# A change to a kernel

A Trainium2 kernel in Tile for eight cores. Each change is traced through the code before it is run; then its result is given, and at the end why.

## The inputs

From the reference program:

~~~python
D_MODEL = 1024
BATCH = 1
SEQ = 1024
DEPTH = 1
MIX_WIDTH = D_MODEL
GDN_WIDTH = MIX_WIDTH // 2
GDN_HEAD_DIM = 64
GDN_HEADS = GDN_WIDTH // GDN_HEAD_DIM
GDN_CHUNK = 64
CONV_K = 5
SGU_WIDTH = MIX_WIDTH - GDN_WIDTH
SGU_GROUPS = 4
SGU_GROUP_DIM = SGU_WIDTH // SGU_GROUPS
SGU_CHUNK = 128
FF_DIM = 4 * D_MODEL
EPS = 1e-6
SPLIT_SIZES = (GDN_WIDTH, GDN_WIDTH, GDN_WIDTH, GDN_WIDTH,
               GDN_HEADS, GDN_HEADS, GDN_HEADS, GDN_HEADS,
               SGU_WIDTH, SGU_WIDTH)
SPLIT_POINTS = tuple(int(s) for s in np.cumsum(SPLIT_SIZES)[:-1])
IN_COLS = sum(SPLIT_SIZES)
kernel_name = "hybrid_gdn_sgu_encoder_block"
_first_inputs = setup_float32
_narrow_inputs = setup_float32
~~~

## The kernel

This version passes the check below. Parts that the changes do not touch are left out, as marked.

~~~python
from contextlib import ExitStack
import numpy as np
import ml_dtypes
from concourse import bass, mybir
AF = mybir.ActivationFunctionType
ALU = mybir.AluOpType
AX = mybir.AxisListType
BF = mybir.dt.bfloat16
F32 = mybir.dt.float32
EPS = 1e-6
LEVELS = (1, 2, 4, 8, 16, 32)
def input_shard_spec():
# ... lines 13 to 19 left out
def _consts():
    i = np.arange(128)
    same = (i[:, None] // 64) == (i[None, :] // 64)
# ... lines 23 to 26 left out
    c = np.arange(64)[None, :]
    parts = {
# ... lines 29 to 32 left out
        "ones_bd": same,
        "uc0": pm <= c,
        "uc1": pm >= c,
        "mb0": np.where(c >= pm, 0.0, -1000.0),
        "mb1": np.where(c <= pm, 0.0, -1000.0),
        "i64": pm == c,
    }
    for b in LEVELS:
        for d in range(2):
            cc = np.array([x for x in range(64) if (x // b) % 2 == d])[None, :]
            parts["nm%d_%d" % (b, d)] = -1.0 * ((pm // (2 * b) == cc // (2 * b)) & ((pm // b) % 2 == 1 - d))
    off, cols, at = {}, [], 0
    for k, v in parts.items():
        v = np.asarray(v, dtype=np.float32)
        off[k] = (at, v.shape[1])
        cols.append(v)
        at += v.shape[1]
    early = [eq, i[:, None] == (i[None, :] + 64) % 128, (i[:, None] // 64) == np.arange(2)[None, :]]
    early = np.concatenate([np.asarray(v, dtype=np.float32) for v in early], axis=1)
    return np.concatenate(cols, axis=1).astype(ml_dtypes.bfloat16), off, early.astype(ml_dtypes.bfloat16)
def kernel(tc, ins, outs):
    nc = tc.nc
    carr, coff, iarr = _consts()
    cdram = nc.inline_tensor(carr, name="kconsts")
    idram = nc.inline_tensor(iarr, name="kident")
    x = ins["x"][0]
    w_in = ins["w_in"][0].rearrange("(k p) c -> p k c", p=128)
    ET = mybir.EngineType
    with ExitStack() as es:
        pool = es.enter_context(tc.sbuf_pool(name="sb", bufs=1))
        pp = es.enter_context(tc.psum_pool(name="ps", bufs=8))
# ... lines 64 to 74 stand in the diff
            return wpool.tile(shape, BF, name=name, tag="w")
        V, A, G, T = nc.vector, nc.scalar, nc.gpsimd, nc.tensor
        mm = T.matmul
        wg = S("wg", [128, 8, 256])
        wgate_all = S("wgate_all", [128, 8, 32])
        xT_ = [W("xT%d" % h, [128, 4, 1024]) for h in range(2)]
        def xT(k):
            return xT_[k // 4][:, k % 4, :]
        cst = S("cst", [128, carr.shape[1]])
        ident_t = S("ident", [128, 258])
        ident, swap, oneblk = ident_t[:, 0:128], ident_t[:, 128:256], ident_t[:, 256:258]
        nmr = S("nmr", [8, 128])
        rows = S("rows", [16, 128])
# ... lines 88 to 90 left out
        vg_bc = S("vg_bc", [128, 512])
        nfin_bc = S("nfin_bc", [128, 1024])
        xo = S("xo", [128, 1024])
        sgw = S("sgw", [128, 4, 128])
        w_sv = W("w_sv", [128, 8, 512])
        w_su = W("w_su", [128, 8, 512])
        w_out = [W("wout%d" % h, [128, 4, 1024]) for h in range(2)]
        w1 = [W("w1_%d" % f, [128, 8, 512]) for f in range(8)]
        def C(key):
            a, n = coff[key]
            return cst[:, a:a + n]
# ... lines 102 to 115 stand in the diff
        cw = ins["conv_w"][0]
        G.dma_start(out=cwr[:], in_=cw.rearrange("t (j c) -> t j c", j=3)[:, :, bass.ds(pid_g * 64, 64)])
        G.dma_start(out=wgate_all[:], in_=w_in[:, :, 2048:2080])
# ... lines 119 to 125 stand in the diff
        nc.sync.dma_start(out=rows[8:12, :], in_=ins["sgu_out_norm"][0])
        nc.sync.dma_start(out=rows[12:16, :], in_=ins["sgu_b"][0])
        nc.sync.dma_start(out=sgw[:], in_=ins["sgu_w"][0].rearrange("g t s -> t g s"))
        nc.sync.dma_start(out=gdn_bc[:], in_=ins["gdn_norm"][0:1, :].to_broadcast([128, 64]))
        nc.sync.dma_start(out=vg_bc[:], in_=ins["sgu_v_norm"][0:1].rearrange("a g c -> a (g c)").to_broadcast([128, 512]))
        for h in range(2):
            nc.sync.dma_start(out=w_out[h][:], in_=ins["w_out"][0].rearrange("(k p) c -> p k c", p=128)[:, 4 * h:4 * h + 4, :])
        for f in range(8):
            nc.sync.dma_start(out=w1[f][:], in_=ins["w_ff1"][0].rearrange("(k p) c -> p k c", p=128)[:, :, f * 512:(f + 1) * 512])
            if f == 3:
                nc.sync.dma_start(out=nfin_bc[:], in_=ins["norm_final"][:].unsqueeze(0).to_broadcast([128, 1024]))
        def bc8(ap, n=64):
            return ap.unsqueeze(1).to_broadcast([128, 8, n])
        def sc64(ap):
            return ap.unsqueeze(2).to_broadcast([128, 8, 64])
        epsb = S("epsb", [128, 1], F32)
        ones1 = S("ones1", [128, 1])
        onesm = S("onesm", [128, 128])
        V.memset(epsb[:], EPS)
        V.memset(ones1[:], 1.0)
        V.memset(onesm[:], 1.0)
        def warm(ps, n):
            for _ in range(n):
                mm(ps[:], lhsT=zz[:, 0:128], rhs=zz[:], start=True, stop=True)
        wps = PS([128, 512], name="warm")
        warm(wps, 6)
        nps = PS([128, 8], name="nps")
        nT = S("nT", [128, 8], F32)
        mm(nps[:], lhsT=nmr[:], rhs=ident[0:8, 0:8], start=True, stop=True)
        V.tensor_copy(nT[:], nps[:])
        warm(wps, 5)
        wgs = S("wgs", [128, 8, 256])
# ... lines 158 to 160 left out
        G.tensor_copy(wgate[:], wgate_all[:].rearrange("p k (g h) -> p k g h", h=8)[:, :, :, bass.ds(pid_g, 1)].rearrange("p k g h -> p k (g h)"))
        V.memset(sgn[:, 0:2], -1.0)
        V.memset(sgn[:, 2:4], 1.0)
        Q_, K_, V_, Z_ = range(4)
        ss_b = PS([128, 8], name="ss")
        gt_b = PS([128, 8, 4], name="gt")
        pj = [PS([128, 512], name="pj%d" % j) for j in range(4)]
        rT = S("rT", [128, 16], F32)
        cwT = S("cwT", [128, 3, 5], F32)
        cdiag = S("cdiag", [128, 3, 5, 128])
        xdiag = S("xdiag", [128, 3, 5, 128])
        xoT = S("xoT", [128, 8, 128])
        swT = S("swT", [128, 4, 128])
        xss = S("xss", [128, 1], F32)
        xr = S("xr", [128, 1], F32)
        ea = S("ea", [128, 2], F32)
        junk = S("junk", [128, 1024])
        mm(ss_b[:], lhsT=zz[:, 0:128], rhs=zz[:, 0:8], start=True, stop=False)
        mm(gt_b[:].rearrange("p a b -> p (a b)"), lhsT=zz[:, 0:128], rhs=zz[:, 0:32], start=True, stop=False)
        def gates(k):
            for t in range(8):
                mm(gt_b[:, t, :], lhsT=xT(k)[:, t * 128:(t + 1) * 128], rhs=wgate2[:, k, :], start=False, stop=False, skip_group_check=True)
        for k in range(8):
# ... lines 184 to 194 stand in the diff
                    for r in (0, 64):
                        mm(cps[r:r + 64, j, :], lhsT=cwr[:, j, :], rhs=ident[0:5, 0:5], start=True, stop=True)
                V.tensor_scalar(cwT[:], cps[:], 0.5, None, op0=ALU.mult)
                V.tensor_mul(wgate2[:], wgate[:], sgn[:].unsqueeze(1).to_broadcast([128, 8, 4]))
                V.tensor_mul(wgate2[:], wgate2[:], nT[:].unsqueeze(2).to_broadcast([128, 8, 4]))
            if k >= 3:
                gates(k - 3)
        for j in (K_, V_, Q_):
            for t in range(5):
# ... lines 204 to 210 stand in the diff
        mm(gt_b[:].rearrange("p a b -> p (a b)"), lhsT=zz[:, 0:128], rhs=zz[:, 0:32], start=False, stop=True)
        lnx = S("lnx", [128, 8], F32)
        rstd = S("rstd", [128, 8], F32)
        rstb = S("rstb", [128, 8])
        A.activation(ea[:], par[:, 0:2], AF.Exp)
        A.activation(lnx[:], ss_b[:], AF.Ln, bias=epsb[:], scale=1.0 / 1024)
        A.activation(rstb[:], lnx[:], AF.Exp, scale=-0.5)
        A.activation(rstd[:], lnx[:], AF.Exp, scale=-0.5)
        rb = S("rb", [128, 512])
        rbp = PS([128, 512], name="rbp")
        for t in range(4):
# ... lines 222 to 229 stand in the diff
        V.tensor_add(gy[:, :, 2:4], gy[:, :, 2:4], par[:, 2:4].unsqueeze(1).to_broadcast([128, 8, 2]))
        A.activation(ga[:], gy[:], AF.Abs)
        A.activation(ga[:], ga[:], AF.Exp, scale=-1.0)
        A.activation(ga[:], ga[:], AF.Ln, bias=1.0)
        A.preload_act_table_set("exp_and_others")
        xp = S("xp", [128, 4, 516])
        G.memset(xp[:, :, 0:2], 0.0)
        G.memset(xp[:, :, 514:516], 0.0)
        def xpm(j):
            V.tensor_mul(xp[:, j, 2:514], pj[j][:], rb[:])
        xpm(K_)
        sp = S("sp", [128, 8, 4], F32)
        V.scalar_tensor_tensor(sp[:], gy[:], 0.0, ga[:], op0=ALU.max, op1=ALU.add)
        gf = S("gf", [128, 4, 8], F32)
        ghi = S("ghi", [128, 4, 8])
        glo = S("glo", [128, 4, 8])
        for d in range(2):
            V.tensor_scalar(gf[:, d, :], sp[:, :, 2 + d], ea[:, d:d + 1], -1.0, op0=ALU.mult, op1=ALU.mult)
        V.tensor_scalar(gf[:, 2:4, :], sp[:, :, 0:2].rearrange("p t d -> p d t"), -1.0, None, op0=ALU.mult)
# ... lines 249 to 259 stand in the diff
            cp = PS([128, 512], name="cp%d" % j)
            for t in range(5):
                mm(cp[:], lhsT=cdiag[:, j, t, :], rhs=xp[:, j, t:t + 512], start=(t == 0), stop=(t == 4))
            for (t, n) in ((4, 2), (3, 1)):
                mm(cp[0:64, 512 - n:512], lhsT=xdiag[:, j, t, 0:64], rhs=xp[:, j, 2:2 + n], start=False, stop=True, skip_group_check=True)
            for (t, n) in ((0, 2), (1, 1)):
                mm(cp[64:128, 0:n], lhsT=xdiag[:, j, t, 64:128], rhs=xp[:, j, 514 - n:514], start=False, stop=True, skip_group_check=True)
            return cp
        def tanh(j, cp):
# ... lines 269 to 288 stand in the diff
            for t in range(4):
                mm(ssn[j][:, t, :], lhsT=sq[:, j, t * 128:(t + 1) * 128], rhs=oneblk, start=True, stop=True)
        def ss8(j):
            return ssn[j][:].rearrange("p t h -> p h t")
        def v8(ap):
            return ap.rearrange("p (h t) -> p h t", h=2)
        def gram(src):
            dst = [PS([128, 4, 64], name="gram") for _ in range(2)]
            for t in range(4):
                for (h, r) in ((0, 0), (1, 64), (0, 64), (1, 0)):
# ... lines 299 to 324 stand in the diff
        MT = S("MT", [128, 2, 8, 64])
        for d in range(2):
# ... lines 327 to 334 stand in the diff
            for n, j in enumerate((a, b)):
                for t in range(4):
                    T.transpose(tp[:, n, t, :], act[:, j, t * 128:(t + 1) * 128], ident)
            return tp
        def untok(eng, tp, n, j):
            src = tp[:, n].rearrange("p t (h c) -> p t h c", h=2)
            dst = tok[:, j].rearrange("p (h t) c -> p t h c", h=2)
            (eng.tensor_copy if eng is V else eng.copy)(dst, src)
        quads = [(p, r) for p in range(8) for r in (0, 64)]
        Xs = [S("xs%d" % d, [128, 8, 64]) for d in range(2)]
        Ts = [S("ts%d" % d, [128, 8, 64]) for d in range(2)]
        E = {}
        for d in range(2):
            G.tensor_copy(Xs[d][:], bc8(i64))
            G.tensor_copy(Ts[d][:], bc8(i64))
        for b in LEVELS:
# ... lines 351 to 390 stand in the diff
        kg = [S("kg%d" % d, [128, 8, 64]) for d in range(2)]
        kd = [S("kd%d" % d, [128, 8, 64]) for d in range(2)]
        dq = [S("dq%d" % d, [128, 8, 64]) for d in range(2)]
# ... lines 394 to 408 stand in the diff
                G.tensor_mul(dq[d][:], bc8(i64), sc64(ecum[:, d, 0, :]))
            G.tensor_mul(sq[:, Q_], act[:, Q_], act[:, Q_])
            G.tensor_mul(zg[:], z_tok, bc8(gdn_bc[:]))
        def half(ap, b, which):
            return ap.rearrange("p (g two b) -> p g two b", two=2, b=b)[:, :, which, :]
        def half8(ap, b, which):
            return ap.rearrange("p t (g two b) -> p (t g) two b", two=2, b=b)[:, :, which, :]
        def sgu_proj(dst, w, ks):
            for k in ks:
                mm(dst[:], lhsT=xoT[:, k, :], rhs=w[:, k, :], start=(k == 0), stop=(k == 7))
        def level(b):
            last = b == LEVELS[-1]
            mx = []
            for d in range(2):
                ps = PS([128, 8, 32], name="mx%d" % d)
                for (p, r) in quads:
                    mm(ps[r:r + 64, p, :], lhsT=MT[r:r + 64, d, p, :], rhs=half(Xs[d][r:r + 64, p, :], b, d), start=True, stop=True)
                mx.append(ps)
            for d in range(2):
                V.tensor_mul(E[b, d][:].rearrange("p t (g two b) -> p t g two b", two=2, b=b)[:, :, :, d, :],
                             mx[d][:].rearrange("p t (g b) -> p t g b", b=b),
                             C("nm%d_%d" % (b, d)).rearrange("p (g b) -> p g b", b=b).unsqueeze(1).to_broadcast([128, 8, 32 // b, b]))
            yield
            for d in range(2):
                if not last:
                    for (p, r) in quads:
                        mm(half(XP[d][r:r + 64, p, :], b, d), lhsT=Ts[d][r:r + 64, p, :], rhs=half(E[b, d][r:r + 64, p, :], b, d), start=False, stop=True, skip_group_check=True)
                for (p, r) in quads:
                    mm(half(TP[d][r:r + 64, p, :], b, 1 - d), lhsT=E[b, d][r:r + 64, p, :], rhs=half(Ts[d][r:r + 64, p, :], b, 1 - d), start=False, stop=True, skip_group_check=True)
                if not last:
                    A.copy(half8(Xs[d][:], b, d), half8(XP[d][:], b, d))
                if d == 0:
                    A.copy(half8(Ts[d][:], b, 1 - d), half8(TP[d][:], b, 1 - d))
# ... lines 442 to 465 stand in the diff
                ps = PS([128, 4, 128])
                for p4 in range(4):
                    p = hh * 4 + p4
                    for (o, rhs) in ((0, vn), (64, kg[d])):
                        for r in (0, 64):
                            mm(ps[r:r + 64, p4, o:o + 64], lhsT=Ts[d][r:r + 64, p, :], rhs=rhs[r:r + 64, p, :], start=True, stop=True)
                if hh == 0:
# ... lines 473 to 478 stand in the diff
            return uw[r:r + 64, d, p, 64:128]
        PT = S("PT", [128, 2, 8, 64])
        PN = S("PN", [128, 8, 64])
        QQ = S("QQ", [128, 2, 8, 64])
        WQ = S("WQ", [128, 2, 8, 64])
        p1 = [PS([128, 8, 64]) for _ in range(2)]
        pn = PS([128, 8, 64])
        for p in range(8):
            for d in range(2):
                for hh in range(2):
                    o, r = d * 64, ((hh + d) % 2) * 64
                    h = r // 64
                    mm(p1[h][o:o + 64, p, :], lhsT=i64[r:r + 64, :], rhs=dg[d][r:r + 64, p, :], start=True, stop=False)
                    mm(p1[h][o:o + 64, p, :], lhsT=NW(d, p, r), rhs=kd[d][r:r + 64, p, :], start=False, stop=True)
            for d in range(2):
                o = r = d * 64
                mm(pn[o:o + 64, p, :], lhsT=i64[r:r + 64, :], rhs=dg[d][r:r + 64, p, :], start=True, stop=False)
                mm(pn[o:o + 64, p, :], lhsT=kd[d][r:r + 64, p, :], rhs=NW(d, p, r), start=False, stop=True)
        A.copy(PN[:], pn[:])
        V.tensor_copy(PT[:, 0], p1[0][:])
        A.copy(PT[:, 1], p1[1][:])
        p2 = [PS([128, 8, 64]) for _ in range(2)]
        for p in range(8):
            for d in range(2):
                for hh in range(2):
                    o, r = d * 64, ((hh + d) % 2) * 64
# ... lines 505 to 513 stand in the diff
                mm(b1[o:o + 64, p, :], lhsT=PN[o:o + 64, p, :], rhs=PT[o:o + 64, e, p, :], start=True, stop=True)
        for p in range(8):
            for d in range(2):
                o, e = d * 64, 1 - d
                mm(b2[o:o + 64, p, :], lhsT=PT[o:o + 64, e, p, :], rhs=QQ[o:o + 64, d, p, :], start=True, stop=False)
# ... lines 519 to 584 stand in the diff
                mm(op[h * 64:h * 64 + 64, p, :], lhsT=WQ[:, h, p, :], rhs=ST[:, p, :], start=False, stop=True, skip_group_check=True)
        osq = S("osq", [128, 8, 64], F32)
        osb = S("osb", [128, 8, 64])
        sso = S("sso", [128, 8], F32)
        for h in range(2):
            A.activation(osq[:, 4 * h:4 * h + 4, :], op[:, 4 * h:4 * h + 4, :], AF.Square)
            V.tensor_reduce(sso[:, 4 * h:4 * h + 4], osq[:, 4 * h:4 * h + 4, :], axis=AX.X, op=ALU.add)
        ms = S("ms", [128, 8], F32)
# ... lines 593 to 599 stand in the diff
        A.activation(fl[:], fl[:], AF.Exp, scale=-0.5, bias=ln64[:, 1:2])
        V.tensor_mul(y[:], y1[:], sc64(fl[:]))
        yt = S("yt", [128, 8, 64])
        with tc.collective(replica_groups=[list(range(8))], shared_outs=[yt[:]], sems=1) as cc:
# ... lines 604 to 646 stand in the diff
        for f in range(8):
            V.tensor_copy(w2[f][0:1, 0, 0:1], yt[0:1, 0, 0:1])
            nc.sync.dma_start(out=w2[f][:], in_=ins["w_ff2"][0].rearrange("(k p) c -> p k c", p=128)[:, 4 * f:4 * f + 4, :])
# ... lines 650 to 657 stand in the diff
                    tp = PS([128, 4, 128], BF)
                    for k in range(4):
                        T.transpose(tp[:, k, :], x2b[:, (4 * n + k) * 128:(4 * n + k + 1) * 128], ident)
                    V.tensor_mul(hT[:, 4 * n:4 * n + 4, :], tp[:], rT[:, 4 * n:4 * n + 4].unsqueeze(2).to_broadcast([128, 4, 128]))
                x2 = S("x2", [128, 1024], F32)
                for n in range(2):
                    V.tensor_add(x2[:, n * 512:(n + 1) * 512], xw[n][:], xo[:, n * 512:(n + 1) * 512])
        x2s = S("x2s", [128, 3], F32)
        junk2 = S("junk2", [128, 1024])
        hr = S("hr", [128, 1], F32)
        for n in range(2):
            A.activation(junk2[:, n * 512:(n + 1) * 512], x2[:, n * 512:(n + 1) * 512], AF.Square, accum_out=x2s[:, n:n + 1])
        V.tensor_add(x2s[:, 2:3], x2s[:, 0:1], x2s[:, 1:2])
        A.activation(hr[:], x2s[:, 2:3], AF.Ln, scale=1.0 / 1024, bias=epsb[:])
        A.activation(hr[:], hr[:], AF.Exp, scale=-1.0)
        ffT = S("ffT", [128, 32, 128])
        for f4 in range(8):
            ps = PS([128, 4, 128])
            for j in range(4):
                for k in range(8):
                    mm(ps[:, j, :], lhsT=w1[f4][:, k, j * 128:(j + 1) * 128], rhs=hT[:, k, :], start=(k == 0), stop=(k == 7))
            rl = R("rl", [128, 4, 128])
            A.activation(rl[:], ps[:], AF.Relu)
            V.tensor_mul(ffT[:, f4 * 4:f4 * 4 + 4, :], rl[:], rl[:])
        ys = [PS([128, 512]) for _ in range(2)]
        for f in range(32):
            for n in range(2):
                mm(ys[n][:], lhsT=ffT[:, f, :], rhs=w2[f // 4][:, f % 4, n * 512:(n + 1) * 512], start=(f == 0), stop=(f == 31))
        x3 = S("x3", [128, 1024], F32)
        for n in range(2):
            V.scalar_tensor_tensor(x3[:, n * 512:(n + 1) * 512], ys[n][:], hr[:, 0:1], x2[:, n * 512:(n + 1) * 512], op0=ALU.mult, op1=ALU.add)
        x3s = S("x3s", [128, 3], F32)
        for n in range(2):
            A.activation(junk2[:, n * 512:(n + 1) * 512], x3[:, n * 512:(n + 1) * 512], AF.Square, accum_out=x3s[:, n:n + 1])
        V.tensor_add(x3s[:, 2:3], x3s[:, 0:1], x3s[:, 1:2])
# ... lines 693 to 699 stand in the diff
        for h, ob in enumerate((oall, oal2)):
            with tc.collective(replica_groups=[list(range(8))], shared_outs=[ob[:]], sems=1) as cc:
                (recv,) = cc.sems
                inc = cc.remote_dma_broadcast_einops(ob[:], ot[:, h * 512:(h + 1) * 512], remote_sem=recv, repeat="R p f -> S p R f")
                cc.wait_inc(recv, inc, acquire=[ob[:]])
            nc.sync.dma_start(out=outs[0][0].rearrange("(r p) d -> p r d", p=128)[:, :, h * 512:(h + 1) * 512], in_=ob[:])
~~~

## The check

Each version is built for the chip and then run in the instruction-level simulator with its race detector on. The run must end, and the outputs must be finite and agree with the reference within bounds. A version can fail by a data race, a semaphore race, a deadlock, NaN or inf, wrong values, a read of memory that it has not written, or a refusal by the build. The simulator fills memory that was never written with NaN and refuses most reads of bytes that still belong to an earlier tile. Tile gives a tile its slot at its first write; tiles of one tag take their slots in the order in which the code first writes them, while other ready work may be reordered; a deadlock over slots is found when the kernel is built. The race detector takes semaphore waits and drains, with what follows from them, as order. Queue order serves between TensorE's matmuls and transposes, except in the row-tile case below; on another engine it does not order a compute instruction's write after an earlier compute instruction's read, whatever the distance. It also counts as data races, when nothing orders them, two engines on one PSUM bank and 32-partition quadrant, reads included; two matmuls from different row tiles of one tiling mode into one bank and quadrant; and two Pool instructions in which different Q7 cores both read or both write the same 16 partitions, the cores being counted from each operand's start partition. A wait on an engine's compute instruction covers its earlier compute instructions. Most reads of SBUF or PSUM bytes last written under another tensor's name are refused, padding included.

## Change 1, to the kernel above

~~~diff
--- before.py
+++ after.py
@@ -64,11 +64,11 @@
         rpool = es.enter_context(tc.sbuf_pool(name="rot", bufs=2))
         wpool = es.enter_context(tc.sbuf_pool(name="wpool", bufs=11))
         es.enter_context(tc.manual_schedule(engines={ET.PE, ET.Activation, ET.DVE, ET.SP}))
-        OFF = {"ot": "th2", "osq": "th0", "sj": "th3", "WQ": "cdiag", "QQ": "xdiag", "PT": "wgs", "mixT": "th1", "vnr": "dr0", "gn": "dr1", "gated": "junk", "junk2": "junk", "hT": "act", "ffT": "u1", "wg": "u1", "xp": "u2", "x2": "u2", "x2b": "tok", "x3": "uw2", "uw": "uw2"}
+        OFF = {"osq": "th0", "sj": "th3", "svr": "th1", "svg": "dr1", "WQ": "cdiag", "QQ": "xdiag", "PT": "wgs", "mixT": "th2", "vnr": "dr0", "gn": "xs0", "gated": "junk", "junk2": "junk", "hT": "act", "ffT": "u1", "wg": "u1", "xp": "u2", "x2": "u2", "x2b": "tok", "x3": "uw2", "uw": "uw2"}
         def S(name, shape, dt=BF):
             return pool.tile(shape, dt, name=name, tag=OFF.get(name, name))
         def R(name, shape, dt=BF):
-            return rpool.tile(shape, dt, name=name, tag=name)
+            return rpool.tile(shape, dt, name=name, tag={"rl": "xsq", "ot": "xsum"}.get(name, name))
         def PS(shape, dt=F32, name="ps"):
             return pp.tile(shape, dt, name=name, tag="ps")
         def W(name, shape):
@@ -102,14 +102,17 @@
         i64 = C("i64")
         for k in range(8):
             nc.sync.dma_start_transpose(out=xT(k), in_=x[:, k * 128:(k + 1) * 128])
-        pid_s = nc.sync.partition_id()
-        nc.scalar.dma_start(out=nmr[:], in_=ins["norm_mix"][0].rearrange("(k p) -> k p", p=128))
-        nc.scalar.dma_start(out=ident_t[:], in_=idram[:, :])
+            if k == 4:
+                pid_s = nc.sync.partition_id()
+                nc.sync.dma_start(out=xo[:], in_=x[bass.ds(pid_s * 128, 128), :])
         pid_a = nc.scalar.partition_id()
         pid_g = nc.gpsimd.partition_id()
         w_head = w_in[:, :, 0:2048].rearrange("p k (j c) -> p k j c", j=4)[:, :, :, bass.ds(pid_a * 64, 64)]
         for k in range(8):
             nc.scalar.dma_start(out=wg[:, k, :].rearrange("p (j c) -> p j c", j=4), in_=w_head[:, k])
+            if k == 0:
+                nc.scalar.dma_start(out=nmr[:], in_=ins["norm_mix"][0].rearrange("(k p) -> k p", p=128))
+                nc.scalar.dma_start(out=ident_t[:], in_=idram[:, :])
         A.preload_act_table_set("natural_log_exp_and_others")
         zz = S("zz", [128, 512])
         V.memset(zz[:], 0.0)
@@ -119,7 +122,6 @@
         for j, nm in enumerate(("a_log_fwd", "a_log_bwd", "dt_bias_fwd", "dt_bias_bwd")):
             G.dma_start(out=par[:, j:j + 1], in_=ins[nm][0:1, 0:1].to_broadcast([128, 1]))
         nc.sync.dma_start(out=cst[:], in_=cdram[:, :])
-        nc.sync.dma_start(out=xo[:], in_=x[bass.ds(pid_s * 128, 128), :])
         nc.sync.dma_start(out=w_sv[:], in_=w_in[:, :, 2592:3104])
         nc.sync.dma_start(out=w_su[:], in_=w_in[:, :, 2080:2592])
         nc.sync.dma_start(out=rows[0:8, :], in_=ins["norm_ffn"][0].rearrange("(k p) -> k p", p=128))
@@ -184,11 +186,24 @@
             V.tensor_scalar(wgs[:, k, :], wg[:, k, :], nT[:, k:k + 1], None, op0=ALU.mult)
             xsq = R("xsq", [128, 1024])
             V.tensor_mul(xsq[:], xT(k), xT(k))
+            if k % 4:
+                xs = R("xsum", [128, 1024])
+                V.tensor_add(xs[:], xsum[:], xsq[:])
+                xsum = xs
+            else:
+                xsum = xsq
             for j in (K_, V_, Q_, Z_):
                 for h in range(2):
                     mm(pj[j][h * 64:h * 64 + 64, :], lhsT=wgs[:, k, j * 64:(j + 1) * 64], rhs=xT(k)[:, h * 512:(h + 1) * 512], start=(k == 0), stop=(k == 7))
-            for t in range(8):
-                mm(ss_b[:, t:t + 1], lhsT=xsq[:, t * 128:(t + 1) * 128], rhs=ones1[:], start=False, stop=False, skip_group_check=True)
+            if k % 4 == 3:
+                for t in range(8):
+                    mm(ss_b[:, t:t + 1], lhsT=xsum[:, t * 128:(t + 1) * 128], rhs=ones1[:], start=False, stop=False, skip_group_check=True)
+            if k == 7:
+                mm(ss_b[:], lhsT=zz[:, 0:128], rhs=zz[:, 0:8], start=False, stop=True)
+            if k == 6:
+                tpx = PS([128, 8, 128], BF, name="tpx")
+                for kk in range(8):
+                    T.transpose(tpx[:, kk, :], xo[:, kk * 128:(kk + 1) * 128], ident)
             if k == 2:
                 cps = PS([128, 3, 5], name="cps")
                 for j in range(3):
@@ -204,7 +219,7 @@
                 A.mul(cdiag[:, j, t, :], ident, cwT[:, j, t:t + 1])
             for t, lo in ((4, 0), (3, 0), (0, 64), (1, 64)):
                 A.mul(xdiag[:, j, t, lo:lo + 64], swap[:, lo:lo + 64], cwT[:, j, t:t + 1])
-        mm(ss_b[:], lhsT=zz[:, 0:128], rhs=zz[:, 0:8], start=False, stop=True)
+        V.tensor_mul(xoT[:], tpx[:], nT[:].unsqueeze(2).to_broadcast([128, 8, 128]))
         gates(5)
         gates(6)
         gates(7)
@@ -222,8 +237,9 @@
             for h in range(2):
                 mm(rbp[h * 64:h * 64 + 64, t * 128:(t + 1) * 128], lhsT=rstb[:, h * 4 + t:h * 4 + t + 1].to_broadcast([128, 64]), rhs=ident, start=True, stop=True)
         A.copy(rb[:], rbp[:])
-        wps = PS([128, 512], name="warm")
-        warm(wps, 5)
+        svp = PS([128, 512], name="svp")
+        for k in range(8):
+            mm(svp[:], lhsT=xoT[:, k, :], rhs=w_sv[:, k, :], start=(k == 0), stop=(k == 7))
         gy = S("gy", [128, 8, 4], F32)
         ga = S("ga", [128, 8, 4], F32)
         V.tensor_mul(gy[:], gt_b[:], rstd[:].unsqueeze(2).to_broadcast([128, 8, 4]))
@@ -249,11 +265,9 @@
         V.tensor_copy(ghi[:], gf[:])
         V.tensor_sub(glo[:], gf[:], ghi[:])
         dr = [S("dr%d" % d, [128, 8, 64]) for d in range(2)]
+        xpm(V_)
         V.tensor_mul(dr[0][:], bc8(C("uc0")), sc64(ghi[:, 0, :]))
         G.tensor_mul(dr[1][:], bc8(C("uc1")), sc64(ghi[:, 1, :]))
-        xpm(V_)
-        xpm(Q_)
-        xpm(Z_)
         act = S("act", [128, 4, 512])
         th = [S("th%d" % j, [128, 512], F32) for j in range(4)]
         def conv(j):
@@ -269,20 +283,6 @@
             A.activation(th[j][:], cp[:], AF.Tanh)
         def silu(j, cp):
             V.scalar_tensor_tensor(act[:, j, :], th[j][:], 1.0, cp[:], op0=ALU.add, op1=ALU.mult)
-        cpk = conv(K_)
-        cum = PS([128, 2, 3, 8], name="cum")
-        for d in range(2):
-            for n, key in enumerate(("ui%d" % d, "ls%d" % d, "ones_bd")):
-                mm(cum[:, d, n, :], lhsT=C(key), rhs=ghi[:, d, :], start=True, stop=False)
-                mm(cum[:, d, n, :], lhsT=C(key), rhs=glo[:, d, :], start=False, stop=True)
-        ecum = S("ecum", [128, 2, 3, 8], F32)
-        gam = S("gam", [128, 2, 8, 64])
-        beta = S("beta", [128, 2, 8], F32)
-        tanh(K_, cpk)
-        silu(K_, cpk)
-        cpv = conv(V_)
-        sq = S("sq", [128, 2, 512])
-        V.tensor_mul(sq[:, K_], act[:, K_], act[:, K_])
         ssn = {}
         def sumsq(j):
             ssn[j] = PS([128, 4, 2], name="ssn")
@@ -299,26 +299,40 @@
                     c0 = t * 128 + r
                     mm(dst[h][r:r + 64, t, :], lhsT=act[h * 64:h * 64 + 64, K_, c0:c0 + 64], rhs=act[h * 64:h * 64 + 64, src, c0:c0 + 64], start=True, stop=True)
             return dst
-        gg = gram(K_)
-        sumsq(K_)
+        cpk = conv(K_)
+        tanh(K_, cpk)
+        silu(K_, cpk)
+        sq = S("sq", [128, 2, 512])
+        V.tensor_mul(sq[:, K_], act[:, K_], act[:, K_])
+        ecum = S("ecum", [128, 2, 3, 8], F32)
+        gam = S("gam", [128, 2, 8, 64])
+        beta = S("beta", [128, 2, 8], F32)
+        dps = []
         for d in range(2):
             dp = PS([128, 8, 64], name="dp%d" % d)
             mm(dp[:], lhsT=ident, rhs=bc8(C("mb%d" % d)), start=True, stop=False)
             mm(dp[:], lhsT=ident, rhs=sc64(ghi[:, 2 + d, :]), start=False, stop=False)
             mm(dp[:], lhsT=ident, rhs=sc64(glo[:, 2 + d, :]), start=False, stop=False)
             mm(dp[:], lhsT=C("ls%d" % d), rhs=dr[d][:], start=False, stop=True)
+            if d == 0:
+                gg = gram(K_)
+                sumsq(K_)
             A.activation(gam[:, d], dp[:], AF.Exp)
-        tanh(V_, cpv)
-        cpq = conv(Q_)
-        tanh(Q_, cpq)
-        A.activation(th[Z_][:], xp[:, Z_, 2:514], AF.Tanh, scale=0.5)
+        cum = PS([128, 2, 3, 8], name="cum")
+        for d in range(2):
+            for n, key in enumerate(("ui%d" % d, "ls%d" % d, "ones_bd")):
+                mm(cum[:, d, n, :], lhsT=C(key), rhs=ghi[:, d, :], start=True, stop=False)
+                mm(cum[:, d, n, :], lhsT=C(key), rhs=glo[:, d, :], start=False, stop=True)
         A.activation(ecum[:], cum[:], AF.Exp)
         A.activation(beta[:], gf[:, 2:4, :], AF.Exp)
-        A.preload_act_table_set("natural_log_exp_and_others")
+        svr = S("svr", [128, 512], F32)
+        A.copy(svr[:], svp[:])
         rk = S("rk", [128, 8], F32)
         ske = S("ske", [128, 8], F32)
         V.tensor_scalar(v8(ske[:]), ss8(K_), EPS, None, op0=ALU.add)
         V.reciprocal(rk[:], ske[:])
+        kn = S("kn", [128, 8], F32)
+        lns = S("lns", [128, 2, 8], F32)
         G1 = S("G1", [128, 8, 64])
         for h in range(2):
             V.tensor_mul(G1[:, 4 * h:4 * h + 4], gg[h][:], rk[:, 4 * h:4 * h + 4].unsqueeze(2).to_broadcast([128, 4, 64]))
@@ -327,8 +341,8 @@
             V.tensor_mul(MT[:, d], gam[:, d], G1[:])
         lam = S("lam", [128, 2, 8], F32)
         V.tensor_mul(lam[:], beta[:], rk[:].unsqueeze(1).to_broadcast([128, 2, 8]))
-        G.tensor_mul(th[Z_][:], th[Z_][:], xp[:, Z_, 2:514])
-        G.tensor_add(act[:, Z_], th[Z_][:], xp[:, Z_, 2:514])
+        xpm(Q_)
+        xpm(Z_)
         tok = S("tok", [128, 4, 8, 64])
         def totok(a, b):
             tp = PS([128, 2, 4, 128], BF, name="tp")
@@ -351,40 +365,42 @@
             for d in range(2):
                 E[b, d] = S("E%d_%d" % (b, d), [128, 8, 64])
                 G.memset(E[b, d][:], 0.0)
-        kn = S("kn", [128, 8], F32)
-        lns = S("lns", [128, 2, 8], F32)
         kqs = S("kqs", [128, 8, 64])
         q_tok, z_tok, k_tok, v_tok = tok[:, Q_], tok[:, Z_], tok[:, K_], tok[:, V_]
-        A.activation(v8(lns[:, K_, :]), ss8(K_), AF.Ln, bias=epsb[:])
-        A.activation(kn[:], lns[:, K_, :], AF.Exp, scale=0.5)
         XP = [PS([128, 8, 64], name="XP%d" % d) for d in range(2)]
         TP = [PS([128, 8, 64], name="TP%d" % d) for d in range(2)]
         for d in range(2):
             mm(XP[d][:], lhsT=ident, rhs=bc8(i64), start=True, stop=True)
             mm(TP[d][:], lhsT=ident, rhs=bc8(i64), start=True, stop=True)
-        def side0():
-            silu(V_, cpv)
-            silu(Q_, cpq)
-        def side1():
+        cps2 = {}
+        def do_conv(j):
+            cps2[j] = conv(j)
+            tanh(j, cps2[j])
+        def do_silu(j):
+            silu(j, cps2[j])
+        def do_z():
+            A.activation(th[Z_][:], xp[:, Z_, 2:514], AF.Tanh, scale=0.5)
+            G.tensor_mul(th[Z_][:], th[Z_][:], xp[:, Z_, 2:514])
+            G.tensor_add(act[:, Z_], th[Z_][:], xp[:, Z_, 2:514])
+        def do_lns():
+            A.preload_act_table_set("natural_log_exp_and_others")
+            A.activation(lns[:, K_, :], ske[:], AF.Ln)
+            A.activation(kn[:], lns[:, K_, :], AF.Exp, scale=0.5)
+            A.activation(junk[:], xo[:], AF.Square, accum_out=xss[:])
+            A.activation(xr[:], xss[:], AF.Ln, scale=1.0 / 1024, bias=epsb[:])
+            A.activation(xr[:], xr[:], AF.Exp, scale=-0.5)
+        def tok_kv():
             tkv = totok(K_, V_)
             untok(V, tkv, 0, K_)
             untok(A, tkv, 1, V_)
-        def side2():
+        def gram_q():
             kq = gram(Q_)
             for h in range(2):
                 A.copy(kqs[:, 4 * h:4 * h + 4], kq[h][:])
-        def side3():
+        def tok_qz():
             tqz = totok(Q_, Z_)
             untok(A, tqz, 0, Q_)
             untok(A, tqz, 1, Z_)
-        def side4():
-            tp = PS([128, 8, 128], BF, name="tp")
-            for kk in range(8):
-                T.transpose(tp[:, kk, :], xo[:, kk * 128:(kk + 1) * 128], ident)
-            V.tensor_mul(xoT[:], tp[:], nT[:].unsqueeze(2).to_broadcast([128, 8, 128]))
-            A.activation(junk[:], xo[:], AF.Square, accum_out=xss[:])
-            A.activation(xr[:], xss[:], AF.Ln, scale=1.0 / 1024, bias=epsb[:])
-            A.activation(xr[:], xr[:], AF.Exp, scale=-0.5)
         vn = S("vn", [128, 8, 64])
         nec = S("nec", [128, 2, 8], F32)
         dl = S("dl", [128, 2, 8], F32)
@@ -394,15 +410,17 @@
         dg = [S("dg%d" % d, [128, 8, 64]) for d in range(2)]
         atT = S("atT", [128, 2, 8, 64])
         zg = S("zg", [128, 8, 64])
-        def chunk_operands():
-            G.tensor_scalar(nec[:], ecum[:, :, 0, :], -1.0, None, op0=ALU.mult)
-            G.tensor_mul(dl[:], ecum[:, :, 1, :], lam[:])
+        G.tensor_scalar(nec[:], ecum[:, :, 0, :], -1.0, None, op0=ALU.mult)
+        G.tensor_mul(dl[:], ecum[:, :, 1, :], lam[:])
+        for d in range(2):
+            G.tensor_mul(dg[d][:], bc8(i64), sc64(ecum[:, d, 2, :]))
+        def operands1():
+            for d in range(2):
+                G.tensor_mul(kg[d][:], k_tok, sc64(nec[:, d, :]))
             G.tensor_mul(vn[:], v_tok, sc64(kn[:]))
             for d in range(2):
-                G.tensor_mul(kg[d][:], k_tok, sc64(nec[:, d, :]))
-            for d in range(2):
                 G.tensor_mul(kd[d][:], k_tok, sc64(dl[:, d, :]))
-                G.tensor_mul(dg[d][:], bc8(i64), sc64(ecum[:, d, 2, :]))
+        def operands2():
             G.tensor_mul(kqs[:], kqs[:], sc64(rk[:]))
             for d in range(2):
                 G.tensor_mul(atT[:, d], gam[:, d], kqs[:])
@@ -442,24 +460,21 @@
                 else:
                     V.tensor_copy(half8(Ts[d][:], b, 1 - d), half8(TP[d][:], b, 1 - d))
             yield
-        fill = {}
-        fill[1] = ([side0], [side1])
-        fill[2] = ([side2], [side3])
-        fill[4] = ([side4], [])
-        fill[8] = ([lambda: sgu_proj(svp, w_sv, range(0, 4))], [lambda: sgu_proj(svp, w_sv, range(4, 6))])
-        fill[16] = ([lambda: sgu_proj(svp, w_sv, range(6, 8)), lambda: sgu_proj(sup, w_su, range(0, 2))], [lambda: sgu_proj(sup, w_su, range(2, 4))])
-        fill[32] = ([lambda: sgu_proj(sup, w_su, range(4, 6))], [lambda: sgu_proj(sup, w_su, range(6, 8))])
+        fill = {
+            1: ([lambda: do_conv(V_)], []),
+            2: ([lambda: do_silu(V_), lambda: do_conv(Q_)], [do_z]),
+            4: ([lambda: do_silu(Q_), tok_kv], [do_lns, operands1]),
+            8: ([gram_q], [tok_qz]),
+            16: ([], []),
+            32: ([], []),
+        }
         for b in LEVELS:
-            if b == 8:
-                svp = PS([128, 512], name="svp")
-                sup = PS([128, 512], name="sup")
-            if b == 4:
-                chunk_operands()
             g = level(b)
             for part in range(2):
                 next(g)
                 for fn in fill[b][part]:
                     fn()
+        operands2()
         uw = S("uw", [128, 2, 8, 128])
         for d in range(2):
             for hh in range(2):
@@ -473,6 +488,8 @@
                     V.tensor_copy(uw[:, d, 0:4, :], ps[:])
                 else:
                     A.copy(uw[:, d, 4:8, :], ps[:])
+        sup = PS([128, 512], name="sup")
+        sgu_proj(sup, w_su, range(4))
         def U(d, p, r):
             return uw[r:r + 64, d, p, 0:64]
         def NW(d, p, r):
@@ -505,9 +522,17 @@
                     mm(p2[r // 64][o:o + 64, p, :], lhsT=kd[d][r:r + 64, p, :], rhs=U(d, p, r), start=True, stop=True)
         V.tensor_copy(QQ[:, 0], p2[0][:])
         A.copy(QQ[:, 1], p2[1][:])
+        p3 = [PS([128, 8, 64], name="p3") for _ in range(2)]
+        for p in range(8):
+            for d in range(2):
+                for hh in range(2):
+                    o, r = d * 64, ((hh + d) % 2) * 64
+                    h = r // 64
+                    mm(p3[h][o:o + 64, p, :], lhsT=q_tok[r:r + 64, p, :], rhs=dq[d][r:r + 64, p, :], start=True, stop=False)
+                    mm(p3[h][o:o + 64, p, :], lhsT=NW(d, p, r), rhs=atT[r:r + 64, d, p, :], start=False, stop=True)
         P2 = S("P2", [128, 8, 64])
         Q2 = S("Q2", [128, 8, 64])
-        b1, b2 = PS([128, 8, 64]), PS([128, 8, 64])
+        b1, b2 = PS([128, 8, 64], name="b1"), PS([128, 8, 64], name="b2")
         for p in range(8):
             for d in range(2):
                 o, e = d * 64, 1 - d
@@ -519,66 +544,70 @@
                 mm(b2[o:o + 64, p, :], lhsT=i64[o:o + 64, :], rhs=QQ[o:o + 64, e, p, :], start=False, stop=True)
         A.copy(P2[:], b1[:])
         V.tensor_copy(Q2[:], b2[:])
+        A.copy(WQ[:, 0], p3[0][:])
+        A.copy(WQ[:, 1], p3[1][:])
         ST = S("ST", [128, 8, 64])
         G.memset(ST[0:64, 0, :], 0.0)
         G.memset(ST[64:128, 7, :], 0.0)
         su = S("su", [128, 4, 128])
         sv = S("sv", [128, 4, 128])
-        op = PS([128, 8, 64])
-        p3 = [PS([128, 8, 64]) for _ in range(2)]
-        w2p = PS([128, 8, 64])
+        vss = S("vss", [128, 2, 4], F32)
+        vr = S("vr", [128, 2, 4], F32)
+        s2 = S("s2", [128, 8], F32)
+        ln64 = S("ln64", [128, 2], F32)
+        G.memset(ln64[:, 0:1], -float(np.log(64.0)))
+        G.memset(ln64[:, 1:2], -0.5 * float(np.log(64.0)) - float(np.log(2.0)))
         def scan(s):
             pf, pb = s, 7 - s
-            ps = PS([128, 64])
+            ps = PS([128, 64], name="scan")
             mm(ps[0:64, :], lhsT=P2[0:64, pf, :], rhs=ST[0:64, pf, :], start=True, stop=True)
             mm(ps[64:128, :], lhsT=P2[64:128, pb, :], rhs=ST[64:128, pb, :], start=True, stop=True)
             V.tensor_add(ST[0:64, pf + 1, :], ps[0:64, :], Q2[0:64, pf, :])
             V.tensor_add(ST[64:128, pb - 1, :], ps[64:128, :], Q2[64:128, pb, :])
-        def wq(p):
-            for d in range(2):
-                for hh in range(2):
-                    o, r = d * 64, ((hh + d) % 2) * 64
-                    h = r // 64
-                    mm(p3[h][o:o + 64, p, :], lhsT=q_tok[r:r + 64, p, :], rhs=dq[d][r:r + 64, p, :], start=True, stop=False)
-                    mm(p3[h][o:o + 64, p, :], lhsT=NW(d, p, r), rhs=atT[r:r + 64, d, p, :], start=False, stop=True)
-        def o_intra(p):
-            for d in range(2):
-                for r in (0, 64):
-                    mm(op[r:r + 64, p, :], lhsT=atT[r:r + 64, d, p, :], rhs=U(d, p, r), start=False, stop=True, skip_group_check=True)
+        A.preload_act_table_set("gelu_and_others")
         scan(0)
-        for p in range(8):
-            wq(p)
-        A.copy(WQ[:, 0], p3[0][:])
-        A.copy(WQ[:, 1], p3[1][:])
+        sgu_proj(sup, w_su, range(4, 6))
+        A.activation(sv[:].rearrange("p a b -> p (a b)"), svr[:], AF.Gelu, scale=xr[:])
+        svg = S("svg", [128, 4, 128])
+        G.tensor_mul(svg[:].rearrange("p a b -> p (a b)"), sv[:].rearrange("p a b -> p (a b)"), vg_bc[:])
         scan(1)
+        sgu_proj(sup, w_su, range(6, 8))
+        A.activation(su[:].rearrange("p a b -> p (a b)"), sup[:], AF.Gelu, scale=xr[:])
+        scan(2)
+        op = PS([128, 8, 64], name="op")
         mm(op[:].rearrange("p a b -> p (a b)"), lhsT=zz[:, 0:128], rhs=zz[:], start=True, stop=True)
-        for p in range(8):
-            o_intra(p)
-        scan(2)
-        sumsq(Q_)
-        A.activation(v8(lns[:, Q_, :]), ss8(Q_), AF.Ln, bias=epsb[:])
-        s2 = S("s2", [128, 8], F32)
-        ln64 = S("ln64", [128, 2], F32)
-        G.memset(ln64[:, 0:1], -float(np.log(64.0)))
-        G.memset(ln64[:, 1:2], -0.5 * float(np.log(64.0)) - float(np.log(2.0)))
-        A.activation(s2[:], lns[:, Q_, :], AF.Exp, scale=-1.0, bias=ln64[:, 0:1])
-        scan(3)
-        for p in range(8):
-            for d in range(2):
-                o, e = d * 64, 1 - d
-                mm(w2p[o:o + 64, p, :], lhsT=PN[o:o + 64, p, :], rhs=WQ[o:o + 64, e, p, :], start=True, stop=True)
-        scan(4)
         for d in range(2):
             o, e = d * 64, 1 - d
             for p in range(8):
                 mm(op[e * 64:e * 64 + 64, p, :], lhsT=WQ[o:o + 64, e, p, :], rhs=QQ[o:o + 64, d, p, :], start=False, stop=True, skip_group_check=True)
+        scan(3)
+        w2p = PS([128, 8, 64], name="w2p")
+        for p in range(8):
+            for d in range(2):
+                o, e = d * 64, 1 - d
+                mm(w2p[o:o + 64, p, :], lhsT=PN[o:o + 64, p, :], rhs=WQ[o:o + 64, e, p, :], start=True, stop=True)
         A.copy(WQ[0:64, 1], w2p[0:64])
         A.copy(WQ[64:128, 0], w2p[64:128])
-        A.preload_act_table_set("gelu_and_others")
-        A.activation(sv[:].rearrange("p a b -> p (a b)"), svp[:], AF.Gelu, scale=xr[:])
-        A.activation(su[:].rearrange("p a b -> p (a b)"), sup[:], AF.Gelu, scale=xr[:])
+        scan(4)
+        def o_intra(ps_):
+            for p in ps_:
+                for d in range(2):
+                    for r in (0, 64):
+                        mm(op[r:r + 64, p, :], lhsT=atT[r:r + 64, d, p, :], rhs=U(d, p, r), start=False, stop=True, skip_group_check=True)
+        o_intra(range(4))
         A.preload_act_table_set("natural_log_exp_and_others")
         scan(5)
+        o_intra(range(4, 8))
+        sumsq(Q_)
+        A.activation(v8(lns[:, Q_, :]), ss8(Q_), AF.Ln, bias=epsb[:])
+        A.activation(s2[:], lns[:, Q_, :], AF.Exp, scale=-1.0, bias=ln64[:, 0:1])
+        rps = PS([128, 16], name="rps")
+        mm(rps[:], lhsT=rows[:], rhs=ident[0:16, 0:16], start=True, stop=True)
+        A.copy(rT[:], rps[:])
+        tps = PS([128, 4, 128], BF, name="tps")
+        for g in range(4):
+            T.transpose(tps[:, g, :], sgw[:, g, :], ident)
+        A.copy(swT[:], tps[:])
         scan(6)
         for p in range(8):
             for h in range(2):
@@ -593,7 +622,12 @@
         fl = S("fl", [128, 8], F32)
         y1 = S("y1", [128, 8, 64])
         y = S("y", [128, 8, 64])
+        sj = S("sj", [128, 4, 128], F32)
+        def group_sq(src, n):
+            for g in range(4):
+                A.activation(sj[:, g, :], src[:, g, :], AF.Square, accum_out=vss[:, n, g:g + 1])
         V.tensor_mul(ms[:], s2[:], sso[:])
+        group_sq(sv, 0)
         A.activation(ms[:], ms[:], AF.Ln, scale=1.0 / 64, bias=epsb[:])
         V.tensor_mul(y1[:], op[:], zg[:])
         V.tensor_add(fl[:], ms[:], lns[:, Q_, :])
@@ -604,43 +638,33 @@
             (recv,) = cc.sems
             inc = cc.remote_dma_broadcast_einops(yt[:], y[:], remote_sem=recv, rearrange="R p S f -> S p R f")
             cc.wait_inc(recv, inc, acquire=[yt[:]])
-        sj = S("sj", [128, 4, 128], F32)
-        vss = S("vss", [128, 2, 4], F32)
-        vr = S("vr", [128, 2, 4], F32)
-        rps = PS([128, 16])
-        mm(rps[:], lhsT=rows[:], rhs=ident[0:16, 0:16], start=True, stop=True)
-        V.tensor_copy(rT[:], rps[:])
-        tp = PS([128, 4, 128], BF)
-        for g in range(4):
-            T.transpose(tp[:, g, :], sgw[:, g, :], ident)
-        V.tensor_copy(swT[:], tp[:])
-        A.activation(sj[:], sv[:], AF.Square)
-        V.tensor_reduce(vss[:, 0, :], sj[:], axis=AX.X, op=ALU.add)
         A.activation(vr[:, 0, :], vss[:, 0, :], AF.Ln, scale=1.0 / 128, bias=epsb[:])
         A.activation(vr[:, 0, :], vr[:, 0, :], AF.Exp, scale=-0.5)
         vnr = S("vnr", [128, 4, 128])
         for g in range(4):
-            V.scalar_tensor_tensor(vnr[:, g, :], sv[:, g, :], vr[:, 0, g:g + 1], vg_bc[:, g * 128:(g + 1) * 128], op0=ALU.mult, op1=ALU.mult)
-        mp = PS([128, 4, 128])
+            V.tensor_scalar(vnr[:, g, :], svg[:, g, :], vr[:, 0, g:g + 1], None, op0=ALU.mult)
+        wps = PS([128, 512], name="warm")
+        warm(wps, 8)
+        mp = PS([128, 4, 128], name="mp")
         for g in range(4):
             mm(mp[:, g, :], lhsT=swT[:, g, :], rhs=vnr[:, g, :], start=True, stop=True)
         gated = S("gated", [128, 4, 128], F32)
         for g in range(4):
             V.scalar_tensor_tensor(gated[:, g, :], mp[:, g, :], rT[:, 12 + g:13 + g], su[:, g, :], op0=ALU.add, op1=ALU.mult)
-        A.activation(sj[:], gated[:], AF.Square)
-        V.tensor_reduce(vss[:, 1, :], sj[:], axis=AX.X, op=ALU.add)
+        group_sq(gated, 1)
         A.activation(vr[:, 1, :], vss[:, 1, :], AF.Ln, scale=1.0 / 128, bias=epsb[:])
         A.activation(vr[:, 1, :], vr[:, 1, :], AF.Exp, scale=-0.5)
         gn = S("gn", [128, 4, 128])
         V.tensor_mul(gn[:], gated[:], vr[:, 1, :].unsqueeze(2).to_broadcast([128, 4, 128]))
         mixT = S("mixT", [128, 8, 128])
+        warm(wps, 6)
         w2 = [W("w2_%d" % f, [128, 4, 1024]) for f in range(8)]
-        xw = [PS([128, 512]) for _ in range(2)]
-        tpy = PS([128, 4, 128], BF)
+        xw = [PS([128, 512], name="xw") for _ in range(2)]
+        tpy = PS([128, 4, 128], BF, name="tpy")
         for c in range(4):
             T.transpose(tpy[:, c, :], yt[:, 2 * c:2 * c + 2, :].rearrange("p a b -> p (a b)"), ident)
-        A.copy(mixT[:, 0:4, :], tpy[:])
-        tpg = PS([128, 4, 128], BF)
+        V.tensor_copy(mixT[:, 0:4, :], tpy[:])
+        tpg = PS([128, 4, 128], BF, name="tpg")
         for g in range(4):
             T.transpose(tpg[:, g, :], gn[:, g, :], ident)
         V.tensor_mul(mixT[:, 4:8, :], tpg[:], rT[:, 8:12].unsqueeze(2).to_broadcast([128, 4, 128]))
@@ -650,8 +674,11 @@
             if f == 0:
                 x2b = S("x2b", [128, 1024])
                 for n in range(2):
-                    for c in range(8):
-                        mm(xw[n][:], lhsT=mixT[:, c, :], rhs=w_out[c // 4][:, c % 4, n * 512:(n + 1) * 512], start=(c == 0), stop=(c == 7))
+                    for c in range(4):
+                        mm(xw[n][:], lhsT=mixT[:, c, :], rhs=w_out[0][:, c, n * 512:(n + 1) * 512], start=(c == 0), stop=False)
+                for n in range(2):
+                    for c in range(4, 8):
+                        mm(xw[n][:], lhsT=mixT[:, c, :], rhs=w_out[1][:, c - 4, n * 512:(n + 1) * 512], start=False, stop=(c == 7))
                     V.tensor_add(x2b[:, n * 512:(n + 1) * 512], xw[n][:], xo[:, n * 512:(n + 1) * 512])
                 hT = S("hT", [128, 8, 128])
                 for n in range(2):
@@ -693,7 +720,7 @@
         fr = S("fr", [128, 1], F32)
         A.activation(fr[:], x3s[:, 2:3], AF.Ln, scale=1.0 / 1024, bias=epsb[:])
         A.activation(fr[:], fr[:], AF.Exp, scale=-0.5)
-        ot = S("ot", [128, 1024])
+        ot = R("ot", [128, 1024])
         V.scalar_tensor_tensor(ot[:], x3[:], fr[:, 0:1], nfin_bc[:], op0=ALU.mult, op1=ALU.mult)
         oall = W("oall", [128, 8, 512])
         oal2 = W("oal2", [128, 8, 512])
~~~

### Trace

1. Hunks in order.
- OFF and R: `ot` moves to tag xsum and `rl` to xsq (rot pool, bufs 2); `svr`→th1, `svg`→dr1, `mixT`→th2, `gn`→xs0.
- Loads: `xo` moves inside the SP transpose loop; `nmr` and `ident_t` follow the first `wg` load.
- k loop: xsum chain, fewer `ss_b` matmuls, early transposes `tpx`; then `xoT`, and `svp` replaces a warm-up.
- `xpm(Q_)` and `xpm(Z_)` move later; conv, gram, `dp` and `cum` are reordered; `svr` is added.
- The level fills are rewritten into `do_conv`, `do_lns`, `operands1`, `operands2` and others.
- `sup`, `p3`, `op` and `w2p` move around the scan; `group_sq` replaces the reduces; `warm`, `xw` and `tpy` change near the end.

2. xsum chain. k=0: `xsum = xsq`. k=1 writes xsum slot 0, k=2 slot 1 (reading slot 0), k=3 slot 0 (reading slot 1). At k=3 eight matmuls read it. k=4 restarts from `xsq`; k=5 takes slot 1, k=6 slot 0 after the k=3 matmuls, k=7 slot 1. Is slot 0 overwritten at k=3 while k=2 still reads it? The k=3 add consumes the k=2 result, so the wait for that result covers the read. At k=2, `xsq` slot 0 was read by the k=1 add; that reuse is a tile release, which Tile tracks. Sums of four bf16 squares feed a mean of 1024 terms, so rounding stays small. k=7 adds to `ss_b` before the closing zero matmul.

3. PSUM up to the convs, 8 banks. warm, nps, ss, gt and pj0–3 fill eight. `cps` at k=2 reuses a bank freed by warm or nps, and `tpx` (8·128·2 = 2048 B, one bank) the other. `rbp` gets the `cps` bank. `svp` can get that of ss, read by the Ln before rbp's input exists. Could it wait on something behind it on PE? No: that Ln and the `xoT` multiply need only earlier PE work.

4. PSUM with pjQ and pjZ held longer. Held: svp, pjQ, pjZ. Then cpk (4), dp0 (5), gram ×2 (7), ssn (8). dp1 takes cpk's bank, released by `silu(K_, cpk)`, which gram already needed. `cum` takes dp0's after `gam` d=0. V reaches `xpm(Q_)` from rk, G1, MT and lam, all fed by earlier PE work. The XP/TP banks then come from svp, pjQ, pjZ, gg, ssn, cum and dp1, none read by an instruction behind them. No cycle.

5. Levels. XP and TP hold 4, mx 2. Level 1 adds cpV (7). Level 2: cpV + mx = 7, cpQ makes 8. Level 4: cpQ + mx, then tkv (8). Level 8: mx + two gram banks = 8, then tqz when mx and gram are drained. Levels 16 and 32 add none. It closes at eight.

6. Values crossing the fills. `do_lns` takes `Ln` of `ske`, which is ss+EPS in the same (h t) order through `v8`; equivalent to the old bias form. `kn` is written in `do_lns` before `operands1` reads it. `tok_kv` follows both silus it needs. `kqs` is written at level 8 and scaled in `operands2`; `z_tok` and `q_tok` come from `tok_qz`. `xr` is written in `do_lns`, before the Gelus. tanh V, Q and Z precede the preload of the log set.

7. Row tiles in `op`. Quadrants of side e receive `lhsT=WQ[o:o + 64, ...]` with o on the other side, and `o_intra` uses rows r equal to the output rows: different row tiles, one bank and quadrant. Is there an order now that the WQ–QQ block comes first? It stands before `scan(3)`. V's `ST` adds wait on scan(3)'s matmuls, which cover the earlier PE work; scan(4)'s matmuls read `ST` slot 4 (forward) and 3 (backward), so PE waits on V. `o_intra(range(4))` is after scan(4). Ordered. The later WQ matmuls use K=128, another tiling mode. The Trainium skill (PSUM page) states that different row tiles into one bank and quadrant collide, so this wait matters.

8. `p3[h]` uses h = r//64, so each bank sees one row tile: d=0,hh=0 gives r=0,h=0; d=1,hh=0 gives r=64,h=1. gram bank h uses rows h·64. `pn` and `w2p` use rows equal to output rows. Nothing collides.

9. Accumulation bits. `op` is zeroed by a start=True matmul over 512 columns, setting every bit, and later matmuls add. `sup` starts at k=0 and stops at k=7 across three calls in its own bank; `xw` has one bank per n.

10. WQ reuse. `w2p` and the op block read WQ before `A.copy(WQ[0:64, 1], ...)` and `A.copy(WQ[64:128, 0], ...)` overwrite halves. Tag cdiag is last read by conv(Q) in level 2, before WQ is written. PT and QQ follow the same tags as earlier.

11. Tag aliases. th1: tanh(K), silu(K), then svr, 2048 B, fully written. th2: silu(V), then mixT, 2048 B, in two halves before reads. th3: Z, then sj. dr1: dp1 reads, then svg, 1024 B. xs0: last used in the levels, then gn. `rl` is fully written (512 of 1024 elements) before its own reads. No read meets another name's bytes.

12. Weight slots, 11. xT0, xT1, w_sv, w_su, wout0–1 and w1_0–4 fill them; w1_5 and w1_6 follow xT, w1_7 follows w_sv, now released sooner. w2_0 takes w_su after sup, w2_1 and w2_2 the wout pair, whose matmuls are in the f==0 body. w2_3–7 follow w1_0–4; five ff1 groups need five banks, and the two `rl` slots do not stop PE.

13. SBUF bytes per partition, tiles rounded to 32. wpool 11·8192 = 90112. rot: xsq 4096 + xsum 4096 = 8192. The named sb tags, taking one name per left-out declaration line (cwr, par, gdn_bc; wgate, wgate2, sgn) and four 128-column masks in lines 29–32, sum to about 114272. Total about 212576 against about 208 KiB (the SBUF page). It fits by a few hundred bytes; the change added 4096 for xsum and dropped 2048 for rl. The margin is thin and rests on unseen shapes.

14. Operands. G reads only SBUF in svg and do_z, from partition 0, so each Q7 core keeps its own partitions. `accum_out` targets are F32 columns. `tensor_scalar` with `vr` takes an F32 [128,1]. The PSUM copies of `rT` and `swT` on A are legal (the PSUM page allows ScalarE reads). `vnr` = svg·vr equals the earlier product. `ln64` is written by G before A reads it.

15. Weighing. No fault was followed to a failure. The riskiest new access is the reversed order of the two row tiles in `op`, closed by scan(4)'s wait on `ST`; next comes the narrow SBUF margin. The forecast is that it passes.

Verdict before the run: it passes the check (chance of passing: 75 in 100).

### Result

The version passed the check.

## Why change 1 passed

A near version deadlocked:

~~~text
concourse.bass_interp.DeadlockException: Deadlock detected!
Tile th2_522 (needed by I-714, InstActivation from kernel.py::283) is waiting for a slot of tag 'th2' (without tag= or offset=, a tile's tag is its name) of pool 'sb' (bufs=1); all of that tag's slots are held by svr_591.
If the tiles on a line above must be live at the same time, raise bufs= for their tag or give some of them another tag.
Core 0, ins I-747, InstTensorCopy from kernel.py::457 deadlocked waiting for instruction I-714, InstActivation from kernel.py::283 to start in instruction I-747
[cut]
~~~

From that version to this one:

~~~diff
--- before.py
+++ after.py
@@ -65,5 +65,5 @@
         wpool = es.enter_context(tc.sbuf_pool(name="wpool", bufs=11))
         es.enter_context(tc.manual_schedule(engines={ET.PE, ET.Activation, ET.DVE, ET.SP}))
-        OFF = {"osq": "th0", "sj": "th3", "svr": "th2", "svg": "dr1", "WQ": "cdiag", "QQ": "xdiag", "PT": "wgs", "mixT": "th1", "vnr": "dr0", "gn": "xs0", "gated": "junk", "junk2": "junk", "hT": "act", "ffT": "u1", "wg": "u1", "xp": "u2", "x2": "u2", "x2b": "tok", "x3": "uw2", "uw": "uw2"}
+        OFF = {"osq": "th0", "sj": "th3", "svr": "th1", "svg": "dr1", "WQ": "cdiag", "QQ": "xdiag", "PT": "wgs", "mixT": "th2", "vnr": "dr0", "gn": "xs0", "gated": "junk", "junk2": "junk", "hT": "act", "ffT": "u1", "wg": "u1", "xp": "u2", "x2": "u2", "x2b": "tok", "x3": "uw2", "uw": "uw2"}
         def S(name, shape, dt=BF):
             return pool.tile(shape, dt, name=name, tag=OFF.get(name, name))
@@ -575,11 +575,5 @@
         A.activation(su[:].rearrange("p a b -> p (a b)"), sup[:], AF.Gelu, scale=xr[:])
         scan(2)
-        w2p = PS([128, 8, 64], name="w2p")
-        for p in range(8):
-            for d in range(2):
-                o, e = d * 64, 1 - d
-                mm(w2p[o:o + 64, p, :], lhsT=PN[o:o + 64, p, :], rhs=WQ[o:o + 64, e, p, :], start=True, stop=True)
         op = PS([128, 8, 64], name="op")
-        scan(3)
         mm(op[:].rearrange("p a b -> p (a b)"), lhsT=zz[:, 0:128], rhs=zz[:], start=True, stop=True)
         for d in range(2):
@@ -587,4 +581,10 @@
             for p in range(8):
                 mm(op[e * 64:e * 64 + 64, p, :], lhsT=WQ[o:o + 64, e, p, :], rhs=QQ[o:o + 64, d, p, :], start=False, stop=True, skip_group_check=True)
+        scan(3)
+        w2p = PS([128, 8, 64], name="w2p")
+        for p in range(8):
+            for d in range(2):
+                o, e = d * 64, 1 - d
+                mm(w2p[o:o + 64, p, :], lhsT=PN[o:o + 64, p, :], rhs=WQ[o:o + 64, e, p, :], start=True, stop=True)
         A.copy(WQ[0:64, 1], w2p[0:64])
         A.copy(WQ[64:128, 0], w2p[64:128])
~~~

With `bufs=1`, whichever tile is written first under a tag holds the slot until its last use, read or write. `A.copy(svr[:], svp[:])` stands before the levels, and svr is not read until `A.activation(sv[:]..., svr[:], AF.Gelu, ...)` between scan(0) and scan(1). With V_ = 2, `do_conv(V_)` in level 1 writes th2.

In the near version svr had tag th2. The message says th2 is needed by I-714, an InstActivation, while svr holds the slot. I-714 is tanh(V_): the message puts it at line 283, which in the diff is `A.activation(th[j][:], cp[:], AF.Tanh)`, and th2 is the tile of V_. The Gelu that would free svr stands behind it on the same engine, so neither can run. Here `"svr": "th1"` follows K_, whose only users, tanh(K_) and silu(K_), come before the copy. `"mixT": "th2"` is first written long after silu(V_).

The other moved lines may matter too, though the message does not name them. The WQ–QQ matmuls and o_intra write op's quadrants from opposite row tiles, which queue order does not separate. Here scan(3) follows the WQ–QQ block, and scan(4) reads the ST values that V writes after scan(3), so PE waits. In the near version scan(3) stood before that block, and scan(4)'s wait did not cover it: likely a data race hidden behind the deadlock (not run).

The slot rule comes from the code's `bufs=1` and the message; the row-tile rule from the check and the PSUM page.

On a chip. No chip run of this version is shown, and a pass in the simulator leaves that open.

The trace in hindsight. The forecast was right. Step 11 decided it: its order "th1: tanh(K), silu(K), then svr" and "th2: silu(V), then mixT" is what avoids the near version's deadlock. It asked only whose bytes are read, though, and did not ask whether a holder's last reader stands behind a waiting writer; steps 3 and 4 asked that for PSUM banks, and step 12 for the weight slots, but no step asked it for th1 and th2. Step 7 closed the row-tile order correctly: scan(3) writes ST slots 4 and 3, and scan(4) reads those two. Step 13 rested on left-out declarations; the pass settles that the build found space, but not its total or its margin. The pass also settles the builder's slot and bank cycles doubted in steps 3 to 5 and 12.

To carry over. When a tile is moved onto another tile's single-slot tag, list first writes and last uses in code order, and check that the earlier holder's last use does not stand behind the next tile's first write on one engine. When blocks around a scan are reordered, recheck which wait or drain separates different row tiles of one tiling mode writing one PSUM bank and quadrant.
